# A change to a kernel

A Trainium2 kernel in raw Bass. Each change is traced through the code before it is run; then its result is given, and at the end why.

## The inputs

From the reference program:

~~~python
D_MODEL = 1024
BATCH = 1
SEQ = 512
DEPTH = 1
CTX_LEN = 256
GRID_W = 64
D_SSD = 1024
SSD_HEAD_DIM = 64
SSD_HEADS = D_SSD // SSD_HEAD_DIM
SSD_GROUPS = 4
SSD_HPG = SSD_HEADS // SSD_GROUPS
SSD_STATE = 128
SSD_CONV = 5
SSD_CHUNK = 128
D_CONV = 1024
SC_WIDTH = 3
D_MIX = D_SSD + D_CONV
XBC_DIM = D_SSD + 2 * SSD_GROUPS * SSD_STATE
IN_COLS = D_SSD + XBC_DIM + 2 * SSD_HEADS + 3 * D_CONV
PEER_HEADS = 8
PEER_N_KEYS = 128
PEER_N_EXPERTS = PEER_N_KEYS * PEER_N_KEYS
PEER_TOPK = 16
PEER_QUERY_DIM = 256
PEER_HALF = PEER_QUERY_DIM // 2
PEER_BLOCK = 128
N_MOD = 6
EPS = 1e-6
kernel_name = "hymba_ssd_shortconv_peer_prefix_block"
_drawn_inputs = setup_inputs
def setup_inputs(seed: int = 0) -> dict:
    key = jax.random.key(seed)
    ks = jax.random.split(key, 24)
    nrm = lambda k, shape, s: jax.random.normal(k, shape, jnp.float32) * s
    gain = lambda k, n: 1.0 + nrm(k, (DEPTH, n), 0.05)
    u = jax.random.uniform(ks[10], (DEPTH, 2, SSD_HEADS), jnp.float32)
    dt0 = jnp.exp(u * (np.log(0.1) - np.log(0.001)) + np.log(0.001)).astype(jnp.float32)
    dt_bias = dt0 + jnp.log(-jnp.expm1(-dt0))
    a_log = jnp.log(jax.random.uniform(ks[11], (DEPTH, 2, SSD_HEADS), jnp.float32, 1.0, 16.0))
    return {
        'x': nrm(ks[0], (BATCH, SEQ, D_MODEL), 1.0),
        'c': nrm(ks[1], (BATCH, D_MODEL), 1.0),
        'ctx': nrm(ks[2], (BATCH, CTX_LEN, D_MODEL), 1.0),
        'c_ctx': nrm(ks[3], (D_MODEL,), 1.0),
        'w_ada': nrm(ks[4], (DEPTH, D_MODEL, N_MOD * D_MODEL), 0.5 * D_MODEL ** -0.5),
        'b_ada': nrm(ks[5], (DEPTH, N_MOD * D_MODEL), 0.02),
        'g_pre_mix': gain(ks[6], D_MODEL),
        'g_post_mix': gain(ks[7], D_MODEL),
        'g_pre_ffn': gain(ks[8], D_MODEL),
        'g_post_ffn': gain(ks[9], D_MODEL),
        'w_in': nrm(ks[12], (DEPTH, D_MODEL, IN_COLS), D_MODEL ** -0.5),
        'ssd_conv_w': nrm(ks[13], (DEPTH, SSD_CONV, XBC_DIM), SSD_CONV ** -0.5),
        'ssd_conv_b': nrm(ks[14], (DEPTH, XBC_DIM), 0.02),
        'ssd_dt_bias': dt_bias,
        'ssd_a_log': a_log,
        'ssd_d': 1.0 + nrm(ks[15], (DEPTH, SSD_HEADS), 0.1),
        'ssd_norm_g': gain(ks[16], D_SSD),
        'sc_conv_w': nrm(ks[17], (DEPTH, SC_WIDTH, D_CONV), SC_WIDTH ** -0.5),
        'sc_norm_g': gain(ks[18], D_CONV),
        'w_out': nrm(ks[19], (DEPTH, D_MIX, D_MODEL), D_MIX ** -0.5),
        'peer_w_q': nrm(ks[20], (DEPTH, D_MODEL, PEER_HEADS * PEER_QUERY_DIM), D_MODEL ** -0.5),
        'peer_keys': nrm(ks[21], (DEPTH, PEER_HEADS, 2, PEER_N_KEYS, PEER_HALF), PEER_HALF ** -0.5),
        'peer_u': nrm(ks[22], (DEPTH, PEER_N_EXPERTS, D_MODEL), D_MODEL ** -0.5),
        'peer_v': nrm(ks[23], (DEPTH, PEER_N_EXPERTS, D_MODEL), D_MODEL ** -0.5),
    }
def setup_inputs(seed=0):
    import zlib
    import numpy as np
    out = dict(_drawn_inputs(seed))
    spreads = {}
    factors = {'g_post_ffn': 3.797}
    for name, (base, spread) in spreads.items():
        noise = np.random.default_rng([zlib.crc32(name.encode()), seed]).standard_normal(out[name].shape)
        drawn = base * np.exp(spread * noise) if base else spread * noise
        out[name] = __import__('jax').numpy.asarray(drawn.astype(out[name].dtype))
    for name, factor in factors.items():
        out[name] = (out[name] * factor).astype(out[name].dtype)
    return out
~~~

## The kernel

This version passes the check below. Parts that the changes do not touch are left out, as marked.

~~~python
from contextlib import ExitStack
import concourse.bass as bass
from concourse import mybir
F32 = mybir.dt.float32
U32 = mybir.dt.uint32
ALU = mybir.AluOpType
ACT = mybir.ActivationFunctionType
AX = mybir.AxisListType.X
P = 128
EPS = 1e-6
KB = 256
CONV_K, SC_K = 5, 3
TOP = 16
NBANK = 8
GRID = 64
TINY = -3.0e38
def build(nc, x, c, ctx_in, c_ctx, w_ada, b_ada, g_pre_mix, g_post_mix, g_pre_ffn, g_post_ffn, w_in,
          conv_w, conv_b, dt_bias, a_log, d_skip, ssd_norm_g, sc_conv_w, sc_norm_g, w_out, w_q, keys,
          u_tab, v_tab, out):
    SEQ, D = x.shape[1], x.shape[2]
    CTX = ctx_in.shape[1]
    KD = D // P
    LT, CT = SEQ // P, CTX // P
    NT = LT + CT
    HEADS = dt_bias.shape[2]
    XBC = conv_w.shape[2]
    NXB = XBC // P
    NX = D // P
    NG = (NXB - NX) // 2
    HPG = HEADS // NG
    HD = D // HEADS
    GW = HPG * HD
    NCTX = NX + NG
    PH, NKEYS = keys.shape[1], keys.shape[3]
    NQ = 2 * PH
    NE = PH * TOP
    O_XBC, O_DT = D, D + XBC
    O_GB = O_DT + 2 * HEADS
    O_GC, O_V = O_GB + D, O_GB + 2 * D
    WCOL = 256
    WRING = 4
# ... lines 42 to 57 left out
    SCHED = [("x", 0), ("x", 1)]
    n_proj = 0
    def add_proj():
        nonlocal n_proj
        if n_proj < len(projs):
            SCHED.append(("proj", n_proj))
            if n_proj and projs[n_proj - 1][0] == "ada2":
                SCHED.append(("adaT", projs[n_proj - 1][1]))
            n_proj += 1
# ... lines 67 to 87 left out
    for kind, n in SCHED:
# ... lines 89 to 96 left out
        elif kind == "r":
            plan += [("rf", *n), ("rb", *n)]
        elif kind == "y" and n[1] % 2 == 0:
            plan.append(("y", n[0], n[1] // 2))
        elif kind == "off":
# ... lines 102 to 115 left out
    with ExitStack() as stack:
        def sb(name, shape, dt=F32):
            return stack.enter_context(nc.sbuf_tensor(name, shape, dt))
        def sem(name):
            return stack.enter_context(nc.semaphore(name))
        arena = sb("arena", [P, 196 * KB])
        def at(kib, *dims):
            n = 1
            for d in dims:
                n *= d
            lo = int(kib * KB)
            v = arena[:, lo:lo + n]
            if len(dims) == 1:
                return v
            names = "abcd"[:len(dims)]
            return v.rearrange(f"p ({' '.join(names)}) -> p {' '.join(names)}", **dict(zip(names, dims)))
# ... lines 132 to 155 left out
        rows = [at(88, D), at(92, D), at(96, D), at(188, D)]
        h2 = at(164, LT, D)
        h2T = at(100, KD, SEQ)
        wqs = [wring[:, n] for n in range(WRING)] + [at(56 + 8 * n, KD, WCOL) for n in range(4)]
# ... lines 160 to 163 left out
        scur = at(156, NQ, NKEYS)
        cand = at(132, PH, TOP * TOP)
        oh1, oh2 = at(140, TOP, TOP), at(141, TOP, TOP)
        vacc = at(188, 2, D)
        gslot = [at(100 + 4 * n, D) for n in range(6)] + [at(180 + 4 * n, D) for n in range(2)]
        NGS = len(gslot)
# ... lines 170 to 172 left out
        A_CW, A_CB, A_NG, A_SG, A_C = 0, 80, 96, 104, 112
        B_SW, B_GPM, B_GQM, B_GPF, B_GQF, B_BA = 0, 24, 32, 40, 48, 56
# ... lines 175 to 182 left out
        SM = [P, 2, NT, HEADS]
# ... lines 184 to 191 left out
        cbm = at(160, 2, NG, P)
        h2c = at(48, D)
        iota_j, iota_i = sb("iota_j", [P, TOP]), sb("iota_i", [P, TOP], mybir.dt.int32)
        def small(half_kib, *dims, dt=F32):
            v = at(half_kib / 2, *dims)
            return v if dt == F32 else v.bitcast(dt)
        sv, si = small(176, NQ, TOP), small(178, NQ, TOP, dt=U32)
        cva, cia = small(182, PH, TOP), small(183, PH, TOP, dt=U32)
        ka, kb = small(192, PH, TOP, dt=U32), small(193, PH, TOP, dt=U32)
        e1, e2 = small(196, PH, TOP), small(197, PH, TOP)
        eidn, gaten = small(198, PH * TOP, dt=U32), small(199, PH, TOP)
        eid, gate = small(104, PH * TOP, dt=U32), small(105, PH * TOP)
        dots, wexp = small(106, PH * TOP), small(107, PH * TOP)
        gsum, ginv = small(194, PH), small(195, PH)
        fss, frs = sb("fss", [P, 1]), sb("frs", [P, 1])
        bank = [stack.enter_context(nc.psum_tensor(f"bank{i}", [P, 512], F32)) for i in range(NBANK)]
# ... lines 208 to 227 left out
        s_xss, s_xr, s_h2 = sem("x1_squares"), sem("x1_root"), sem("h2_ready")
        s_scur, s_cv, s_ge = sem("scores_staged"), sem("candidates_ranked"), sem("gate_exp")
        s_pick, s_eid = sem("experts_picked"), sem("expert_ids_ready")
        s_gsl = [sem(f"row{i}_landed") for i in range(NGS)]
        s_used, s_gelu = sem("row_used"), sem("gelu_ready")
        s_fss, s_froot, s_fin, s_out = sem("out_squares"), sem("out_root"), sem("out_ready"), sem("out_stored")
        s_dve, s_gate, s_pgate = sem("dve_step"), sem("dve_wait_passed"), sem("pool_wait_passed")
        def hT_tile(m, k):
            a, i = (hTl, m) if m < LT else (hTc, m - LT)
            return a[:, k, i * P:(i + 1) * P]
        def bank_of(name):
            return bank[unit[name] % NBANK]
        def claim(name):
            u = unit[name]
            if u >= NBANK:
                nc.tensor.wait_ge(free[u % NBANK], u // NBANK)
            return bank[u % NBANK]
        def filled(ins, name):
            ins.then_inc(full[unit[name] % NBANK], 1)
        def release(ins, name):
            ins.then_inc(free[unit[name] % NBANK], 1)
        def await_read(eng, name):
            u = unit[name]
            eng.wait_ge(free[u % NBANK], u // NBANK + 1)
        def await_filled(eng, name):
            u = unit[name]
            eng.wait_ge(full[u % NBANK], u // NBANK + 1)
        def await_bank(eng, name):
            await_filled(eng, name)
            return bank_of(name)
        loads, users = [], []
        def add_load(w, off, j, user):
            loads.append((w, off, j))
            users.append(user)
# ... lines 262 to 289 left out
        def _(sp):
            rA = [(A_CW, conv_w[0].rearrange("k (c p) -> (k c) p", p=P)),
                  (A_CB, conv_b.rearrange("a (c p) -> (a c) p", p=P)),
                  (A_NG, ssd_norm_g.rearrange("a (c p) -> (a c) p", p=P)),
                  (A_SG, sc_norm_g.rearrange("a (c p) -> (a c) p", p=P)),
                  (A_C, c.rearrange("a (c p) -> (a c) p", p=P)),
                  (A_C + KD, c_ctx.rearrange("(c p) -> c p", p=P))]
            rB = [(B_SW, sc_conv_w[0].rearrange("k (c p) -> (k c) p", p=P)),
                  (B_GPM, g_pre_mix.rearrange("a (c p) -> (a c) p", p=P)),
                  (B_GQM, g_post_mix.rearrange("a (c p) -> (a c) p", p=P)),
                  (B_GPF, g_pre_ffn.rearrange("a (c p) -> (a c) p", p=P)),
                  (B_GQF, g_post_ffn.rearrange("a (c p) -> (a c) p", p=P)),
                  (B_BA, b_ada.rearrange("a (c p) -> (a c) p", p=P))]
            for dst, srcs in ((rowA, rA), (rowB, rB)):
                for r, src in srcs:
                    sp.dma_start(dst[r:r + src.shape[0], :], src).then_inc(s_rows, 16)
            for n, (w, off, j) in enumerate(loads):
                if n >= WRING:
                    user = users[n - WRING]
                    if isinstance(user, int):
                        sp.wait_ge(s_wused, user)
                    else:
                        await_filled(sp, user)
                src = w[:, off + j * WCOL:off + (j + 1) * WCOL].rearrange("(k p) n -> p k n", p=P)
                sp.dma_start(wring[:, n % WRING], src).then_inc(s_w[n % WRING], 16)
            await_filled(sp, ("wo", 3, 1, 1))
            for n in range(WRING, 2 * WRING):
                src = w_q[0][:, n * WCOL:(n + 1) * WCOL].rearrange("(k p) n -> p k n", p=P)
                sp.dma_start(wqs[n], src).then_inc(s_wq[n - WRING], 16)
        @block.gpsimd
        def _(pool):
# ... lines 321 to 323 left out
            nc.gpsimd.memset(ones[:], 1.0).then_inc(s_cst2, 1)
            nc.gpsimd.iota(iota_i[:], pattern=[[1, TOP]], base=0, channel_multiplier=0).then_inc(s_cst2, 1)
            pool.wait_ge(s_cst2, 5)
            nc.gpsimd.affine_select(out=ident[:], in_=ident[:], compare_op=ALU.not_equal, fill=1.0, base=0,
# ... lines 328 to 333 left out
            for kind, n in SCHED:
                if kind == "r":
# ... lines 336 to 339 left out
                    for d, tri in enumerate((upper, lower)):
                        if b >= 2:
                            await_filled(pool, (("rf", "rb")[d], (b - 2) // NG, (b - 2) % NG))
                        nc.gpsimd.tensor_tensor(
# ... lines 344 to 346 left out
                            ALU.mult).then_inc(s_atri, 1)
                elif kind == "proj" and projs[n][0] == "gb":
                    ct = projs[n][1]
                    await_read(pool, ("gb", ct))
# ... lines 351 to 365 left out
            def tile(t, first):
                pool.wait_ge(s_eid, t + 1)
                nc.gpsimd.sem_inc(s_pgate, 1)
                for half, tab in enumerate((u_tab[0], v_tab[0])):
                    for k in range(NE):
                        n = half * NE + k
                        if not (first and n < NGS):
                            pool.wait_ge(s_used, t * (2 * NE) + n - NGS + 1)
                            nc.gpsimd.sem_inc(s_pgate, 1)
                        nc.gpsimd.indirect_dma_start(
                            gslot[n % NGS], None, tab, bass.IndirectOffsetOnAxis(eid[:, k:k + 1], 0)
                        ).then_inc(s_gsl[n % NGS], 16)
            tile(0, True)
# ... lines 379 to 381 left out
        def _(pe):
            mm, tr = nc.tensor.matmul, nc.tensor.transpose
            def weights(n):
                pe.wait_ge(s_w[n % WRING], 16 * (n // WRING + 1))
                return wring[:, n % WRING]
# ... lines 387 to 390 left out
            def ada(name, first, lhs, rows_):
                ps = claim(name)
                for i in range(2):
                    w = weights(first + i)
                    for k in range(KD):
                        last = mm(ps[0:rows_, i * WCOL:(i + 1) * WCOL], lhs(k), w[:, k, :],
                                  start=(k == 0), stop=(k == KD - 1))
                    if i == 0:
                        last.then_inc(s_wused, 1)
                filled(last, name)
# ... lines 401 to 417 left out
            def project_T(name, w, j, hT, n):
                ps = claim(name)
                for k in range(KD):
                    last = mm(ps[:, 0:n], w[:, k, j * P:(j + 1) * P], hT[:, k, :],
                              start=(k == 0), stop=(k == KD - 1))
                filled(last, name)
                return last
# ... lines 425 to 463 left out
            NA = NT * HEADS
# ... lines 465 to 469 left out
            def proj(n):
                kind, ct = projs[n]
                if kind == "ada2":
                    ada((kind, ct), proj_load[kind, ct], lambda k: cs[:, :, k], 2)
                else:
                    project_T((kind, ct), weights(proj_load[kind, ct]), ct % 2, hTl, SEQ)
            def step(k):
                d, m = steps[k]
                pe.wait_ge(s_xst, k + 1)
                for h in range(2):
                    ps = claim(("st", k, h))
                    for g in range(2):
                        gg = 2 * h + g
                        last = mm(ps[:, g * GW:(g + 1) * GW], Bt[:, m, gg * P:(gg + 1) * P],
                                  xst[:, k % 2, gg * GW:(gg + 1) * GW], start=True, stop=True)
                    filled(last, ("st", k, h))
            def c_times_b(m):
                ps = claim(("cb", m))
                for g in range(NG):
                    last = mm(ps[:, g * P:(g + 1) * P], xbl[:, NX + g, m * P:(m + 1) * P],
                              xbl[:, NX + NG + g, m * P:(m + 1) * P], start=True, stop=True)
                filled(last, ("cb", m))
            def decay_sums(mg):
                m, g = mg
                for d, nm in enumerate(("rf", "rb")):
                    ps = claim((nm, m, g))
                    b = m * NG + g
                    pe.wait_ge(s_atri, 2 * b + d + 1)
                    filled(mm(ps[:, :], ones[:], atri[:, (2 * b + d) % 4], start=True, stop=True), (nm, m, g))
# ... lines 499 to 515 left out
            def entering(m):
                await_read(pe, ("st", len(steps) - 1, 1))
                for nm, hs in (("of", hf), ("ob", hb)):
                    for h in range(2):
                        ps = claim((nm, m, h))
                        for g in range(2):
                            gg = 2 * h + g
                            last = mm(ps[:, g * GW:(g + 1) * GW], xbl[:, NX + NG + gg, m * P:(m + 1) * P],
                                      hs[:, m, gg * GW:(gg + 1) * GW], start=True, stop=True)
                        filled(last, (nm, m, h))
            def ada_T(g):
                ps = claim(("ada2T", g))
                await_read(pe, ("ada2", g))
                for j in range(4):
                    last = tr(ps[:, 2 * j:2 * j + 2], mrow2[0:2, j * P:(j + 1) * P], ident[0:2, 0:2])
                filled(last, ("ada2T", g))
# ... lines 532 to 575 left out
            for m in range(LT):
                pe.wait_ge(s_h2, m + 1)
                for h in range(2):
                    ps = claim(("h2T", m, h))
                    for k in range(4):
                        last = tr(ps[:, k * P:(k + 1) * P], h2[:, m, (4 * h + k) * P:(4 * h + k + 1) * P], ident[:])
                    filled(last, ("h2T", m, h))
                await_read(pe, ("h2T", m, 1))
# ... lines 584 to 610 left out
        def _(act):
            A = nc.scalar.activation
# ... lines 613 to 635 left out
                             bias=mod1[:, k, v:v + 1], scale=mod1[:, KD + k, v:v + 1])
                release(last, ("hT", m, 0))
            for ct in range(NXB):
                await_read(act, ("xl", ct))
                A(xbl[:, ct], xbl[:, ct], ACT.Silu).then_inc(s_xb, 1)
                if ct < NCTX:
                    await_read(act, ("xc", ct))
                    A(xbc_c[:, ct], xbc_c[:, ct], ACT.Silu).then_inc(s_xb, 1)
            for hq in range(4):
                for m in range(LT):
                    ps = await_bank(act, ("z", hq, m))
                    release(A(zs[:, m, hq * WCOL:(hq + 1) * WCOL], ps[:, 0:WCOL], ACT.Silu), ("z", hq, m))
            act.wait_ge(s_dtx, 1)
            A(dte, dta, ACT.Exp).then_inc(s_dte, 1)
            act.wait_ge(s_dtx, 2)
            A(dtl, dtu, ACT.Ln).then_inc(s_dtl, 1)
            act.wait_ge(s_vec, 48)
            A(alog[:], alog[:], ACT.Exp).then_inc(s_dtl, 1)
            for m in range(NT):
                ps = await_bank(act, ("xsT", m, 1))
                release(A(xs[:, m, 512:1024], ps[:, :], ACT.Copy), ("xsT", m, 1))
            for m in range(NT):
                ps = await_bank(act, ("bT", m))
                release(A(Bt[:, m, :], ps[:, :], ACT.Copy), ("bT", m))
            act.wait_ge(s_acs, 1)
            A(eacs[:], acs[:], ACT.Exp).then_inc(s_edec, 1)
            A(edec[:], tot, ACT.Exp).then_inc(s_edec, 1)
            A(wst[:], wst[:], ACT.Exp).then_inc(s_edec, 1)
            for kind, n in SCHED:
                if kind == "proj" and projs[n][0] == "gc":
                    ct = projs[n][1]
                    ps = await_bank(act, ("gc", ct))
                    if ct >= 2:
                        await_read(act, ("v", ct - 2))
                    release(A(gcs[:, ct % 2], ps[:, :], ACT.Copy), ("gc", ct))
                elif kind == "proj" and projs[n][0] == "ada2":
                    g = projs[n][1]
                    ps = await_bank(act, ("ada2", g))
                    if g:
                        await_filled(act, ("ada2T", g - 1))
                    release(A(mrow2[0:2, :], ps[0:2, :], ACT.Copy), ("ada2", g))
                elif kind == "r":
                    m, g = n
                    for d, nm in enumerate(("rf", "rb")):
                        await_read(act, (nm, m, g))
                        buf = mdec[:, (2 * (m * NG + g) + d) % 4]
                        A(buf, buf, ACT.Exp).then_inc(s_dec, 1)
            act.wait_ge(s_y, LT)
            for m in range(LT):
                for g in range(NG):
                    A(xst[:, m % 2, g * GW:(g + 1) * GW] if m < 2 else xdt[:, m % 2, g * GW:(g + 1) * GW],
                      zs[:, m, g * GW:(g + 1) * GW], ACT.Square,
                      accum_out=gss[:, m * NG + g:m * NG + g + 1]).then_inc(s_gss, 1)
            act.wait_ge(s_gss, LT * NG)
            A(grs[:], gss[:], ACT.Sqrt, bias=epsc[:, 0:1], scale=1.0 / GW).then_inc(s_groot, 1)
            await_read(act, "scsum")
            A(scss[:], scss[:], ACT.Sqrt, bias=epsc[:, 0:1], scale=1.0 / D).then_inc(s_scr, 1)
            for r in range(4):
                for h in range(2):
                    ps = await_bank(act, ("row", r, h))
                    release(A(rows[r][:, h * 512:(h + 1) * 512], ps[:, :], ACT.Copy), ("row", r, h))
            for m in range(LT):
                for h in range(2):
                    ps = await_bank(act, ("yT", m, h))
                    for k in range(4):
                        kk = 4 * h + k
                        last = A(yT[:, kk, m * P:(m + 1) * P], ps[:, k * P:(k + 1) * P], ACT.Copy,
                                 scale=colA[:, A_NG + kk:A_NG + kk + 1])
                    release(last, ("yT", m, h))
            act.wait_ge(s_scn, 1)
            n = 0
            for nq in range(4):
                for tp in range(2):
                    ps = await_bank(act, ("wo", nq, 1, tp))
                    if n >= 2:
                        await_read(act, ("wo", (n - 2) // 2, 0, n % 2))
                    for i in range(2):
                        m = 2 * tp + i
                        last = A(sBt[:, n % 2, i * WCOL:(i + 1) * WCOL], ps[:, i * WCOL:(i + 1) * WCOL], ACT.Copy,
                                 scale=scss[:, m:m + 1])
                    release(last, ("wo", nq, 1, tp))
                    n += 1
            await_read(act, ("wo", 3, 0, 1))
            for m in range(LT):
                A(h2[:, m], mix[:, m], ACT.Square, accum_out=mss[:, m:m + 1]).then_inc(s_mss, 1)
            act.wait_ge(s_mss, LT)
            A(mrs[:], mss[:], ACT.Sqrt, bias=epsc[:, 0:1], scale=1.0 / D).then_inc(s_mr, 1)
            for q4 in range(NQ // 4):
                ps = await_bank(act, ("kT", q4))
                release(A(kTt[:, 4 * q4:4 * q4 + 4, :].rearrange("p a b -> p (a b)"), ps[:, :], ACT.Copy),
                        ("kT", q4))
            for m in range(LT):
                act.wait_ge(s_x1n, m + 1)
                A(mix[:, m], x1[:, m], ACT.Square, accum_out=xss[:, m:m + 1]).then_inc(s_xss, 1)
            act.wait_ge(s_xss, LT)
            A(xrs[:], xss[:], ACT.Sqrt, bias=epsc[:, 0:1], scale=1.0 / D).then_inc(s_xr, 1)
            def queries(m):
                if m:
                    await_filled(act, ("q", m - 1, 3))
                for h in range(2):
                    ps = await_bank(act, ("h2T", m, h))
                    release(A(h2Tt[:, 4 * h:4 * h + 4, :].rearrange("p k t -> p (k t)"), ps[:, :], ACT.Copy),
                            ("h2T", m, h))
                def copy_q(q4):
                    ps = await_bank(act, ("q", m, q4))
                    if q4 >= 2:
                        await_filled(act, ("qT", m, q4 - 2))
                    elif m:
                        await_filled(act, ("qT", m - 1, q4 + 2))
                    release(A(qt[:, q4 % 2], ps[:, :], ACT.Copy), ("q", m, q4))
                copy_q(0)
                copy_q(1)
                for q4 in range(4):
                    ps = await_bank(act, ("qT", m, q4))
                    if q4 >= 2:
                        await_filled(act, ("s", m, q4 - 2))
                    elif m:
                        await_filled(act, ("s", m - 1, q4 + 2))
                    release(A(qTt[:, q4 % 2].rearrange("p i t -> p (i t)"), ps[:, :], ACT.Copy), ("qT", m, q4))
                    if q4 < 2:
                        copy_q(q4 + 2)
                    ps = await_bank(act, ("s", m, q4))
                    if m and q4 == 0:
                        act.wait_ge(s_pick, m)
                    release(A(scur[:, 4 * q4:4 * q4 + 4, :].rearrange("p i n -> p (i n)"), ps[:, :], ACT.Copy),
                            ("s", m, q4))
                await_read(act, ("s", m, 3))
                nc.scalar.sem_inc(s_scur, 1)
            def gates(m):
                act.wait_ge(s_cv, m + 1)
                A(gaten, gaten, ACT.Exp).then_inc(s_ge, 1)
            queries(0)
            gates(0)
            queries(1)
            for m in range(LT):
                if m + 1 < LT:
                    gates(m + 1)
                act.wait_ge(s_used, m * (2 * NE) + NE)
                A(wexp, dots, ACT.Gelu_apprx_tanh).then_inc(s_gelu, 1)
                if m + 2 < LT:
                    queries(m + 2)
                act.wait_ge(s_fss, m + 1)
                A(frs[:], fss[:], ACT.Sqrt, bias=epsc[:, 0:1], scale=1.0 / D).then_inc(s_froot, 1)
                act.wait_ge(s_fin, m + 1)
                act.dma_start(out[0, m * P:(m + 1) * P, :], vacc[:, 0]).then_inc(s_out, 16)
                act.wait_ge(s_out, 16 * (m + 1))
        @block.vector
        def _(dve):
            V = nc.vector
            count, base = [0], [0]
            def post(ins):
                count[0] += 1
                ins.then_inc(s_dve, 1)
            def settle(back=0):
                dve.wait_ge(s_dve, base[0] + count[0] - back)
            def link(ins):
                post(ins)
                settle()
            def read_link(ins, name):
                release(ins, name)
                await_read(dve, name)
            V.memset(epsc[:], EPS).then_inc(s_dti, 1)
            ps = await_bank(dve, "rowsA")
            release(V.tensor_copy(colA[:], ps[:, 0:P]), "rowsA")
            ps = await_bank(dve, "rowsB")
            read_link(V.tensor_copy(colB[:, 0:nB], ps[:, 0:nB]), "rowsB")
            dve.wait_ge(s_sqrt, 1)
            link(V.reciprocal(rstd[:], rstd[:]))
            for m in range(NT):
                V.tensor_scalar(xin[:, m], xin[:, m], rstd[:, m:m + 1], None, ALU.mult).then_inc(s_xn, 1)
            ps = await_bank(dve, "ada1T")
            read_link(V.tensor_tensor(mod1[:], ps[:, 0:4 * KD].rearrange("p (j v) -> p j v", v=2),
                                      colB[:, B_BA:B_BA + 2 * KD].unsqueeze(2).to_broadcast([P, 2 * KD, 2]),
                                      ALU.add), "ada1T")
            link(V.tensor_scalar(mod1[:, KD:], mod1[:, KD:], 1.0, None, ALU.add))
            V.tensor_tensor(mod1[:, KD:], mod1[:, KD:],
                            colB[:, B_GPM:B_GPM + KD].unsqueeze(2).to_broadcast([P, KD, 2]),
                            ALU.mult).then_inc(s_mod1, 1)
            dve.wait_ge(s_mod1, 1)
            for m in range(NT):
                v = 0 if m < LT else 1
                ps = await_bank(dve, ("hT", m, 1))
                for k in range(4):
                    last = V.tensor_scalar(hT_tile(m, 4 + k), ps[:, k * P:(k + 1) * P],
                                           mod1[:, KD + 4 + k, v:v + 1], mod1[:, 4 + k, v:v + 1], ALU.mult, ALU.add)
                release(last, ("hT", m, 1))
            def rows_of(ap, width):
                return ap.rearrange("p (r w) -> p r w", w=width)
            def tap(dst, src, k, taps, w):
                o = k - taps // 2
                n = dst.shape[-1]
                d = dst[:, :, max(0, -o):n - max(0, o)]
                s = src[:, :, max(0, o):n + min(0, o)]
                return V.scalar_tensor_tensor(out=d, in0=s, scalar=w, in1=d, op0=ALU.mult, op1=ALU.add)
            for ct in range(NXB):
                sides = [(("xl", ct), xbl[:, ct], SEQ, GRID)]
                if ct < NCTX:
                    sides.append((("xc", ct), xbc_c[:, ct], CTX, CTX))
                views = []
                for name, dst, n, wd in sides:
                    ps = await_bank(dve, name)
                    views.append((name, rows_of(dst, wd), rows_of(ps[:, 0:n], wd)))
                for name, d, s in views:
                    post(V.tensor_scalar(d, s, colA[:, A_CW + 2 * NXB + ct:A_CW + 2 * NXB + ct + 1],
                                         colA[:, A_CB + ct:A_CB + ct + 1], ALU.mult, ALU.add))
                for k in (0, 1, 3, 4):
                    for i, (name, d, s) in enumerate(views):
                        settle(len(views) - 1 - (i if k == 4 else 0))
                        w = colA[:, A_CW + k * NXB + ct:A_CW + k * NXB + ct + 1]
                        if k == 4:
                            release(tap(d, s, k, CONV_K, w), name)
                        else:
                            post(tap(d, s, k, CONV_K, w))
            dve.wait_ge(s_vec, 48)
            ps = await_bank(dve, "dt")
            read_link(V.tensor_tensor(dtx, ps[:, 0:NT * 2 * HEADS].rearrange("p (m d h) -> p d m h", m=NT, d=2),
                                 dtb[:].rearrange("p (d h) -> p d h", d=2).unsqueeze(2).to_broadcast(SM), ALU.add),
                      "dt")
            link(V.tensor_scalar(dta, dtx, -1.0, None, ALU.mult))
            link(V.tensor_tensor(dta, dta, dtx, ALU.min))
            V.sem_inc(s_dtx, 1)
            dve.wait_ge(s_dte, 1)
            link(V.tensor_scalar(dtu, dte, 1.0, None, ALU.add))
            V.sem_inc(s_dtx, 1)
            post(V.tensor_scalar(dts[:], dtu, -1.0, None, ALU.add))
            post(V.tensor_scalar(dtx, dtx, 0.0, None, ALU.max))
            settle()
            link(V.tensor_tensor(dts[:], dte, dts[:], ALU.subtract))
            dve.wait_ge(s_dtl, 2)
            link(V.reciprocal(dte, dtu))
            link(V.tensor_tensor(dts[:], dts[:], dte, ALU.mult))
            link(V.tensor_tensor(dts[:], dts[:], dtl, ALU.add))
            link(V.tensor_tensor(dts[:], dts[:], dtx, ALU.add))
            link(V.tensor_scalar(alog[:], alog[:], -1.0, None, ALU.mult))
            link(V.tensor_tensor(adec[:], dts[:], alog[:].rearrange("p (d h) -> p d h", d=2).unsqueeze(2)
                                 .to_broadcast(SM), ALU.mult))
            V.sem_inc(s_a, 1)
            for m in range(NT):
                ps = await_bank(dve, ("xsT", m, 0))
                release(V.tensor_copy(xs[:, m, 0:512], ps[:, :]), ("xsT", m, 0))
            ps = await_bank(dve, "acs")
            NA = NT * HEADS
            flat = "p d m h -> p (d m h)"
            post(V.tensor_copy(acs[:].rearrange(flat), ps[:, 0:2 * NA]))
            read_link(V.tensor_copy(tot.rearrange(flat), ps[:, 2 * NA:4 * NA]), "acs")
            link(V.tensor_tensor(wst[:], tot, acs[:], ALU.subtract))
            V.sem_inc(s_acs, 1)
            dve.wait_ge(s_edec, 3)
            link(V.tensor_tensor(wst[:], wst[:], dts[:], ALU.mult))
            await_read(dve, ("xsT", NT - 1, 1))
            await_read(dve, ("xsT", NT - 1, 0))
            def heads(ap):
                return ap.rearrange("p (h d) -> p h d", d=HD)
            def per_head(ap, n=HEADS):
                return ap.unsqueeze(2).to_broadcast([P, n, HD])
            def scaled_x(k):
                d, m = steps[k]
                if k >= 2:
                    await_filled(dve, ("st", k - 2, 1))
                V.tensor_tensor(heads(xst[:, k % 2]), heads(xs[:, m]), per_head(wst[:, int(d == "b"), m, :]),
                                ALU.mult).then_inc(s_xst, 1)
            def step(k):
                d, m = steps[k]
                di = int(d == "b")
                hs = hf if d == "f" else hb
                order = [s[1] for s in steps if s[0] == d]
                i = order.index(m)
                slots = [1, 0, 1, 2, 3] if d == "f" else [2, 3, 2, 1, 0]
                dst = slots[i]
                for h in range(2):
                    ps = await_bank(dve, ("st", k, h))
                    cols = slice(h * 512, (h + 1) * 512)
                    if i == 0:
                        read_link(V.tensor_copy(hs[:, dst, cols], ps[:, :]), ("st", k, h))
                    else:
                        src = slots[i - 1]
                        link(V.tensor_tensor(heads(hs[:, dst, cols]), heads(hs[:, src, cols]),
                                             per_head(edec[:, di, m, 8 * h:8 * h + 8], 8), ALU.mult))
                        read_link(V.tensor_tensor(hs[:, dst, cols], hs[:, dst, cols], ps[:, :], ALU.add),
                                  ("st", k, h))
            wcol = lambda ct, k: colB[:, B_SW + k * NX + ct:B_SW + k * NX + ct + 1]
# ... lines 917 to 930 left out
            def ada_T(g):
                ps = await_bank(dve, ("ada2T", g))
                j = B_BA + 2 * KD + 4 * g
                release(V.tensor_tensor(modr[:, 4 * g:4 * g + 4], ps[:, 0:8].rearrange("p (j v) -> p j v", v=2)[:, :, 0],
                                        colB[:, j:j + 4], ALU.add), ("ada2T", g))
            def c_times_b(m):
                if m >= 1:
                    await_filled(dve, ("y", m - 1, 1))
                for d in range(2):
                    V.tensor_tensor(heads(xdt[:, d]), heads(xs[:, m]), per_head(dts[:, d, m, :]), ALU.mult) \
                        .then_inc(s_xdt, 1)
                cb = await_bank(dve, ("cb", m)).rearrange("p (g l) -> p g l", g=NG)
                tri_g = lambda tri: tri[:].unsqueeze(1).to_broadcast([P, NG, P])
                post(V.tensor_tensor(cbm[:, 0], cb, tri_g(upper), ALU.mult))
                read_link(V.tensor_tensor(cbm[:, 1], cb, tri_g(lower), ALU.mult), ("cb", m))
            def decay_sums(mg):
# ... lines 947 to 962 left out
            def decay_matrix(mg):
                m, g = mg
                b = m * NG + g
                for d in range(2):
                    buf = mdec[:, (2 * b + d) % 4].rearrange("p (r l) -> p r l", l=P)
                    dve.wait_ge(s_dec, 2 * b + d + 1)
                    V.tensor_tensor(buf, buf, cbm[:, d, g].unsqueeze(1).to_broadcast([P, HPG, P]),
                                    ALU.mult).then_inc(s_m, 1)
            def diagonal_part(mh):
                m, h = mh
                cols = slice(h * 512, (h + 1) * 512)
                link(V.tensor_tensor(heads(yacc[:, cols]), heads(xs[:, m, cols]),
                                     per_head(drow[:, 8 * h:8 * h + 8], 8), ALU.mult))
                ps = await_bank(dve, ("y", m, h))
                read_link(V.tensor_tensor(yacc[:, cols], yacc[:, cols], ps[:, :], ALU.add), ("y", m, h))
            def output(m):
                for di, nm in enumerate(("of", "ob")):
                    for h in range(2):
                        cols = slice(h * 512, (h + 1) * 512)
                        ps = await_bank(dve, (nm, m, h))
                        read_link(V.tensor_tensor(heads(yoff[:, cols]), heads(ps[:, :]),
                                                  per_head(eacs[:, di, m, 8 * h:8 * h + 8], 8), ALU.mult),
                                  (nm, m, h))
                        link(V.tensor_tensor(yacc[:, cols], yacc[:, cols], yoff[:, cols], ALU.add))
                V.tensor_tensor(zs[:, m], zs[:, m], yacc, ALU.mult).then_inc(s_y, 1)
                dve.wait_ge(s_y, m + 1)
            await_read(dve, ("z", 3, LT - 1))
            parts = {"proj": proj, "adaT": ada_T, "x": scaled_x, "step": step, "cb": c_times_b,
                     "r": decay_sums, "m": decay_matrix, "diag": diagonal_part, "out": output}
            for kind, n in SCHED:
                if kind in parts:
                    parts[kind](n)
            dve.wait_ge(s_groot, 1)
            link(V.reciprocal(grs[:], grs[:]))
            for m in range(LT):
                V.tensor_tensor(zs[:, m].rearrange("p (g w) -> p g w", g=NG),
                                zs[:, m].rearrange("p (g w) -> p g w", g=NG),
                                grs[:, m * NG:(m + 1) * NG].unsqueeze(2).to_broadcast([P, NG, GW]),
                                ALU.mult).then_inc(s_yn, 1)
            ps = await_bank(dve, "scsum")
            release(V.tensor_copy(scss[:], ps[:, 0:LT]), "scsum")
            dve.wait_ge(s_scr, 1)
            link(V.reciprocal(scss[:], scss[:]))
            for ct in range(NX):
                last = V.tensor_scalar(scT[:, ct], scT[:, ct], colA[:, A_SG + ct:A_SG + ct + 1], None, ALU.mult)
            last.then_inc(s_scn, 1)
            link(V.tensor_scalar(modr[:, 2 * KD:3 * KD], modr[:, 2 * KD:3 * KD], 1.0, None, ALU.add))
            post(V.tensor_tensor(mod2[:, 0:KD], modr[:, 0:KD], colB[:, B_GQM:B_GQM + KD], ALU.mult))
            post(V.tensor_tensor(mod2[:, KD:2 * KD], modr[:, 3 * KD:4 * KD], colB[:, B_GQF:B_GQF + KD], ALU.mult))
            post(V.tensor_tensor(mod2[:, 2 * KD:3 * KD], modr[:, 2 * KD:3 * KD], colB[:, B_GPF:B_GPF + KD], ALU.mult))
            V.tensor_copy(mod2[:, 3 * KD:4 * KD], modr[:, KD:2 * KD]).then_inc(s_mod2, 1)
            n = 0
            for nq in range(4):
                for tp in range(2):
                    ps = await_bank(dve, ("wo", nq, 0, tp))
                    await_read(dve, ("wo", nq, 1, tp))
                    for i in range(2):
                        m = 2 * tp + i
                        last = V.tensor_tensor(mix[:, m, nq * WCOL:(nq + 1) * WCOL],
                                               ps[:, i * WCOL:(i + 1) * WCOL],
                                               sBt[:, n % 2, i * WCOL:(i + 1) * WCOL], ALU.add)
                    release(last, ("wo", nq, 0, tp))
                    n += 1
            await_read(dve, ("wo", 3, 0, 1))
            dve.wait_ge(s_mr, 1)
            await_read(dve, ("row", 3, 1))
            dve.wait_ge(s_x1, 16)
            link(V.reciprocal(mrs[:], mrs[:]))
            for m in range(LT):
                link(V.scalar_tensor_tensor(out=mix[:, m], in0=mix[:, m], scalar=mrs[:, m:m + 1],
                                            in1=rows[ROW_GT1], op0=ALU.mult, op1=ALU.mult))
                V.tensor_tensor(x1[:, m], x1[:, m], mix[:, m], ALU.add).then_inc(s_x1n, 1)
            dve.wait_ge(s_xr, 1)
            link(V.reciprocal(xrs[:], xrs[:]))
            for m in range(LT):
                link(V.scalar_tensor_tensor(out=h2[:, m], in0=x1[:, m], scalar=xrs[:, m:m + 1],
                                            in1=rows[ROW_SC2], op0=ALU.mult, op1=ALU.mult))
                V.tensor_tensor(h2[:, m], h2[:, m], rows[ROW_SH2], ALU.add).then_inc(s_h2, 1)
            def top16(vals, out_v, out_i, lists):
                back = len(lists) - 1
                V.sem_inc(s_gate, 1)
                for j in lists:
                    post(V.max(out_v[:, j, 0:8], vals[:, j]))
                for j in lists:
                    settle(back)
                    V.sem_inc(s_gate, 1)
                    post(V.max_index(out_i[:, j, 0:8], out_v[:, j, 0:8], vals[:, j]))
                for j in lists:
                    settle(back)
                    V.sem_inc(s_gate, 1)
                    post(V.match_replace(vals[:, j], out_v[:, j, 0:8], vals[:, j], TINY))
                for j in lists:
                    settle(back)
                    V.sem_inc(s_gate, 1)
                    post(V.max(out_v[:, j, 8:16], vals[:, j]))
                for j in lists:
                    settle(back)
                    V.sem_inc(s_gate, 1)
                    post(V.max_index(out_i[:, j, 8:16], out_v[:, j, 8:16], vals[:, j]))
                settle()
            sq2 = [P, TOP, TOP]
            jrow = iota_j[:].unsqueeze(1).to_broadcast(sq2)
            def pick_head(h):
                top16(scur, sv, si, (2 * h, 2 * h + 1))
                c3 = cand[:, h].rearrange("p (a b) -> p a b", a=TOP)
                link(V.tensor_tensor(c3, sv[:, 2 * h].unsqueeze(2).to_broadcast(sq2),
                                     sv[:, 2 * h + 1].unsqueeze(1).to_broadcast(sq2), ALU.add))
                top16(cand, cva, cia, (h,))
                post(V.tensor_scalar(ka[:, h], cia[:, h], 4, None, ALU.logical_shift_right))
                post(V.tensor_scalar(kb[:, h], cia[:, h], TOP - 1, None, ALU.bitwise_and))
                settle(1)
                post(V.tensor_tensor(oh1, ka[:, h].unsqueeze(2).to_broadcast(sq2), jrow, ALU.is_equal))
                settle(1)
                post(V.tensor_tensor(oh2, kb[:, h].unsqueeze(2).to_broadcast(sq2), jrow, ALU.is_equal))
                settle(1)
                post(V.tensor_tensor(oh1, oh1, si[:, 2 * h].unsqueeze(1).to_broadcast(sq2), ALU.mult))
                settle(1)
                post(V.tensor_tensor(oh2, oh2, si[:, 2 * h + 1].unsqueeze(1).to_broadcast(sq2), ALU.mult))
                settle(1)
                post(V.tensor_reduce(e1[:, h], oh1, AX, ALU.add))
                settle(1)
                post(V.tensor_reduce(e2[:, h], oh2, AX, ALU.add))
                settle()
            def pick_end(t):
                V.tensor_tensor(gaten, cva, cva[:, :, 0:1].to_broadcast([P, PH, TOP]),
                                ALU.subtract).then_inc(s_cv, 1)
                link(V.scalar_tensor_tensor(out=e1, in0=e1, scalar=float(NKEYS), in1=e2,
                                            op0=ALU.mult, op1=ALU.add))
                post(V.tensor_copy(eidn, e1.rearrange("p h k -> p (h k)")))
                dve.wait_ge(s_ge, t + 1)
                link(V.tensor_reduce(gsum, gaten, AX, ALU.add))
                link(V.reciprocal(ginv, gsum))
                V.tensor_tensor(gaten, gaten, ginv.unsqueeze(2).to_broadcast([P, PH, TOP]),
                                ALU.mult).then_inc(s_pick, 1)
                dve.wait_ge(s_pick, t + 1)
            def experts(t, more):
                post(V.tensor_copy(eid, eidn))
                post(V.tensor_copy(gate, gaten.rearrange("p h k -> p (h k)")))
                V.tensor_copy(h2c, h2[:, bass.ds(t, 1), :].rearrange("p a d -> p (a d)")).then_inc(s_eid, 1)
                dve.wait_ge(s_eid, t + 1)
                if more:
                    dve.wait_ge(s_scur, t + 2)
                for k in range(NE):
                    s = k % NGS
                    if more and k and k % TOP == 0:
                        pick_head(k // TOP - 1)
                    dve.wait_ge(s_gsl[s], t * (2 * NE // NGS * 16) + 16 * (k // NGS + 1))
                    V.tensor_tensor_reduce(gslot[s], gslot[s], h2c, 1.0, 0.0, ALU.mult, ALU.add,
                                           dots[:, k:k + 1]).then_inc(s_used, 1)
                if more:
                    pick_head(PH - 1)
                    pick_end(t + 1)
                dve.wait_ge(s_gelu, t + 1)
                link(V.tensor_tensor(wexp, wexp, gate, ALU.mult))
                for k in range(NE):
                    n = NE + k
                    s = n % NGS
                    dve.wait_ge(s_gsl[s], t * (2 * NE // NGS * 16) + 16 * (n // NGS + 1))
                    a = vacc[:, k % 2]
                    if k < 2:
                        V.tensor_scalar(a, gslot[s], wexp[:, k:k + 1], None, ALU.mult).then_inc(s_used, 1)
                    else:
                        dve.wait_ge(s_used, t * (2 * NE) + n - 1)
                        V.scalar_tensor_tensor(out=a, in0=gslot[s], scalar=wexp[:, k:k + 1], in1=a,
                                               op0=ALU.mult, op1=ALU.add).then_inc(s_used, 1)
                dve.wait_ge(s_used, t * (2 * NE) + 2 * NE)
                link(V.tensor_tensor(vacc[:, 0], vacc[:, 0], vacc[:, 1], ALU.add))
                V.tensor_tensor_reduce(vacc[:, 1], vacc[:, 0], vacc[:, 0], 1.0, 0.0, ALU.mult, ALU.add,
                                       fss[:]).then_inc(s_fss, 1)
                dve.wait_ge(s_froot, t + 1)
                link(V.reciprocal(frs[:], frs[:]))
                link(V.scalar_tensor_tensor(out=vacc[:, 0], in0=vacc[:, 0], scalar=frs[:, 0:1],
                                             in1=rows[ROW_GT2], op0=ALU.mult, op1=ALU.mult))
                V.tensor_tensor(vacc[:, 0], vacc[:, 0], x1[:, bass.ds(t, 1), :].rearrange("p a d -> p (a d)"),
                                ALU.add).then_inc(s_fin, 1)
            PER_TILE = 5 * (NQ + PH) + 9 * PH + 10
            dve.wait_ge(s_scur, 1)
            for h in range(PH):
                pick_head(h)
            pick_end(0)
            start = count[0]
            count[0] = 0
            with dve.Fori(0, LT - 1) as t:
                base[0] = t * PER_TILE + start
                experts(t, True)
                assert count[0] == PER_TILE, count[0]
            base[0] = (LT - 1) * PER_TILE + start
            count[0] = 0
            experts(LT - 1, False)
_INS = ["x", "c", "ctx", "c_ctx", "w_ada", "b_ada", "g_pre_mix", "g_post_mix", "g_pre_ffn", "g_post_ffn",
        "w_in", "ssd_conv_w", "ssd_conv_b", "ssd_dt_bias", "ssd_a_log", "ssd_d", "ssd_norm_g",
        "sc_conv_w", "sc_norm_g", "w_out", "peer_w_q", "peer_keys", "peer_u", "peer_v"]
def kernel(**inputs):
    import numpy as np
    import concourse.bacc as bacc
    from concourse.bass_utils import run_bass_kernel_spmd
    nc = bacc.Bacc("TRN2", target_bir_lowering=False, num_devices=1)
    arrays, args = {}, []
    for name in _INS:
        a = np.ascontiguousarray(inputs[name])
        arrays[f"in_{name}"] = a
        args.append(nc.dram_tensor(f"in_{name}", a.shape, mybir.dt.from_np(a.dtype), kind="ExternalInput").ap())
    out = nc.dram_tensor("out", inputs["x"].shape, F32, kind="ExternalOutput").ap()
    build(nc, *args, out)
    r = run_bass_kernel_spmd(nc, [arrays], core_ids=[0])
    return r.results[0]["out"]
~~~

## The check

Each version is built for the chip and then run in the instruction-level simulator with its race detector on. The run must end, and the outputs must be finite and agree with the reference within bounds. A version can fail by a data race, a semaphore race, a deadlock, NaN or inf, wrong values, a read of memory that it has not written, or a refusal by the build. The simulator fills memory that was never written with NaN and refuses most reads of bytes that still belong to an earlier tile.

## Change 1, to the kernel above

~~~diff
--- before.py
+++ after.py
@@ -1096,28 +1096,29 @@
                                 ALU.mult).then_inc(s_pick, 1)
                 dve.wait_ge(s_pick, t + 1)
             def experts(t, more):
-                post(V.tensor_copy(eid, eidn))
                 post(V.tensor_copy(gate, gaten.rearrange("p h k -> p (h k)")))
-                V.tensor_copy(h2c, h2[:, bass.ds(t, 1), :].rearrange("p a d -> p (a d)")).then_inc(s_eid, 1)
-                dve.wait_ge(s_eid, t + 1)
+                link(V.tensor_copy(h2c, h2[:, bass.ds(t, 1), :].rearrange("p a d -> p (a d)")))
                 if more:
                     dve.wait_ge(s_scur, t + 2)
                 for k in range(NE):
                     s = k % NGS
-                    if more and k and k % TOP == 0:
-                        pick_head(k // TOP - 1)
+                    if more and k and k % (2 * NE // PH) == 0:
+                        pick_head(k // (2 * NE // PH) - 1)
                     dve.wait_ge(s_gsl[s], t * (2 * NE // NGS * 16) + 16 * (k // NGS + 1))
                     V.tensor_tensor_reduce(gslot[s], gslot[s], h2c, 1.0, 0.0, ALU.mult, ALU.add,
                                            dots[:, k:k + 1]).then_inc(s_used, 1)
-                if more:
-                    pick_head(PH - 1)
-                    pick_end(t + 1)
                 dve.wait_ge(s_gelu, t + 1)
                 link(V.tensor_tensor(wexp, wexp, gate, ALU.mult))
                 for k in range(NE):
                     n = NE + k
                     s = n % NGS
+                    if more and k in PICKS:
+                        pick_head(PH // 2 - 1 + PICKS.index(k))
+                    if more and k == NE - 4:
+                        pick_end(t + 1)
                     dve.wait_ge(s_gsl[s], t * (2 * NE // NGS * 16) + 16 * (n // NGS + 1))
+                    if more and k == NE - 1:
+                        V.tensor_copy(eid, eidn).then_inc(s_eid, 1)
                     a = vacc[:, k % 2]
                     if k < 2:
                         V.tensor_scalar(a, gslot[s], wexp[:, k:k + 1], None, ALU.mult).then_inc(s_used, 1)
@@ -1135,11 +1136,13 @@
                                              in1=rows[ROW_GT2], op0=ALU.mult, op1=ALU.mult))
                 V.tensor_tensor(vacc[:, 0], vacc[:, 0], x1[:, bass.ds(t, 1), :].rearrange("p a d -> p (a d)"),
                                 ALU.add).then_inc(s_fin, 1)
+            PICKS = [n * NE // (PH // 2 + 2) for n in range(PH // 2 + 1)]
             PER_TILE = 5 * (NQ + PH) + 9 * PH + 10
             dve.wait_ge(s_scur, 1)
             for h in range(PH):
                 pick_head(h)
             pick_end(0)
+            V.tensor_copy(eid, eidn).then_inc(s_eid, 1)
             start = count[0]
             count[0] = 0
             with dve.Fori(0, LT - 1) as t:
~~~

### Trace

**Step 1. The hunks, in order.**
- Head of `experts`: the `eid` copy leaves. The `gate` copy stays a `post`. The `h2c` copy becomes a `link` on `s_dve` instead of an `s_eid` increment, and DVE's wait on `s_eid` goes.
- First expert loop: `pick_head` runs at k a multiple of `2 * NE // PH`. It touches `scur`, `sv`, `si`, `cand`, `cva`, `cia`, `ka`, `kb`, `oh1`, `oh2`, `e1`, `e2`.
- Between the loops: `pick_head(PH - 1)` and `pick_end(t + 1)` are removed. That removes `s_cv` and `s_pick` increments and a wait on `s_ge` from this place.
- Second loop: `pick_head` at `PICKS`, `pick_end(t + 1)` at k = NE - 4, and the `eid` copy with an `s_eid` increment at k = NE - 1.
- Setup: `PICKS` is defined, and a first `eid` copy with an `s_eid` increment follows `pick_end(0)`.

**Step 2. Trip counts and heads.** NE = 128 and PH = 8. `2 * NE // PH` is 32, so the first loop picks at k = 32, 64, 96, heads 0, 1, 2. `PICKS` is `[n * 128 // 6 for n in range(5)]` = 0, 21, 42, 64, 85. The heads there are 3 + index: 3, 4, 5, 6, 7. Each head is picked once, and `pick_end` comes at k = 124, after head 7. `PICKS` is assigned before `experts` is first called, so the name resolves.

**Step 3. Does PER_TILE still match?** The constant ends in + 10. Old single steps: eid, gate, four in `pick_end` (e1, eidn, gsum, ginv), the wexp product, and three in the tail: 10. New: gate, h2c, the same four, one, three: 10. The `eid` copies increment `s_eid`, not `s_dve`. The assertion holds, and `base[0]` stays right in every trip.

**Step 4. Does the earlier `eid` overwrite hit gathers still reading offsets?** At k = 127, n = 255 and s = 7. The preceding wait is `dve.wait_ge(s_gsl[s], t * 512 + 16 * 32)`, which is the full total of slot 7 for tile t. Every k before it waited for its own gather, so slots 0 to 6 have reached n = 254 and below. With all 256 gathers landed (a DMA's full 16 means its data has landed, as the Trainium skill's "DMA: Bandwidth & Descriptors" states), their offsets have been read. This access is ordered.

**Step 5. Is the right `eidn` copied?** `post(V.tensor_copy(eidn, ...))` in `pick_end` is followed by `link(V.tensor_reduce(gsum, ...))`, whose settle covers both. The copy at k = 127 comes after k = 124, and the copy before the loop comes after `pick_end(0)`. Both read settled data. The next write of `eidn` follows DVE waits on next-tile gathers, which Pool issues only after `s_eid`, so the copy is complete by then.

**Step 6. Semaphore values on Pool.** `tile(t, ...)` waits for `s_eid` at t + 1. The copy before the loop gives 1; trips t = 0, 1, 2 give 2, 3, 4. Tile 3 waits for 4. With `s_eid` now raised before n = 255 is used, can a new gather overwrite a slot? For tile t + 1 and n = 0, the wait is `(t + 1) * 256 - 7` on `s_used`, reached when n = 248, slot 0's last user, is done. For n = 7 it is (t + 1) * 256, after n = 255. That closes the slot question.

**Step 7. `gate` and `h2c`.** `gate` is rewritten only at the head of `experts`, after the preceding tile's wexp product was linked. The later `pick_end` writes `gaten`, which is separate. `h2c` is settled before its first reader. The prior tile's readers are covered by the wait on `s_used` at `t * 256 + 256`. Neither yields a fault.

**Step 8. Do picks interleaved with accumulation share bytes?** `vacc` spans 188 to 196 KiB. Row slots span 100 to 124 and 180 to 188. The pick scratch sits in 88 to 92, 96 to 100, 132 to 142 and 156 to 164. The small weights lie at 52 to 54. There is no overlap among these.

**Step 9. What depended on the removed `pick_end`?** Its first instruction ends in `.then_inc(s_cv, 1)`. The waiter is ScalarE's `gates(m)`: `act.wait_ge(s_cv, m + 1)`. The diff changes no line of ScalarE, whose loop reads:

`if m + 1 < LT: gates(m + 1)`
`act.wait_ge(s_used, m * (2 * NE) + NE)`
`A(wexp, dots, ACT.Gelu_apprx_tanh).then_inc(s_gelu, 1)`

Thus ScalarE passes `gates(m + 1)` before it issues the Gelu of tile m. With m = 0, `gates(1)` waits for `s_cv` at 2.

**Step 10. Who raises `s_cv` to 2?** `pick_end(0)` raises it to 1. `pick_end(1)` raises it to 2, and now runs in `experts(0, True)` at k = 124 of the second loop. Before that loop stands `dve.wait_ge(s_gelu, t + 1)`, here `s_gelu` at 1. The only increment of `s_gelu` is the Gelu behind `gates(1)`.

The cycle is closed: DVE waits for `s_gelu` = 1, and ScalarE waits for `s_cv` = 2, which DVE issues later in its own order. Before the change, `pick_end(t + 1)` stood ahead of the `s_gelu` wait and opened it.

**Step 11. Can another path break the cycle?** ScalarE's waits are in program order, and `gates(0)` has consumed only the value 1. Pool raises neither semaphore: after its initial eight row gathers it continues until `s_used` stops at 128. The last rows it can issue are n up to 135, and then it waits for a use of n = 128. All three engines stand still in tile 0.

**Step 12. Does anything fail earlier?** The first loop of tile 0 runs heads 0 to 2 after `dve.wait_ge(s_scur, t + 2)`, which `queries(1)` supplies before ScalarE reaches `gates(1)`. ScalarE's rewrite of `scur` in `queries(2)` lies behind the stuck wait. The reordered accesses up to that point are ordered, by steps 4 to 8.

**Step 13. Weighing.** The cycle between `s_gelu` and `s_cv` is certain on every schedule, in the first trip. No race or build fault was found ahead of it. The forecast is a deadlock in tile 0, with VectorE before the wexp product and ScalarE in `gates(1)`.

Verdict before the run: it deadlocks (chance of passing: 2 in 100).

### Result

The version deadlocked.

~~~text
DeadlockException: Deadlock detected!
simulate(): machine quiescent with 9 timeline(s) still parked — deadlock:
  Core 0: ACT waits for DVE, DVE waits for ACT.
  The program has branches, so an instruction said to be still to come may never run.
  Core 0: ACT is stuck at I-6357 (Activation, kernel.py:766): candidates_ranked (Sem168) is 1 and must be >= 2. DVE I-9860 (TensorTensor, kernel.py:1087) would add 1, but comes 567 instructions after I-8688, where DVE is stuck.
  Core 0: DVE is stuck at I-8688 (TensorTensor, kernel.py:1111): gelu_ready (Sem181) is 0 and must be >= 1. ACT I-6359 (Activation, kernel.py:774) would add 1, but comes 2 instructions after I-6357, where ACT is stuck; 3 more instructions would add to it.
  Core 0: PE is stuck at I-5613 (EventSemaphore, just before kernel.py:595): bank5_free (Sem113) is 33 and must be >= 34. ACT I-6364 (Activation, kernel.py:737) would add 1, but comes 5 instructions after I-6357, where ACT is stuck; 3 more instructions would add to it.
  Core 0: SP is stuck at I-10590 (EventSemaphore, just after kernel.py:318): barrier_Pool_Activation_PE_DVE_SP_release (Sem97) is 0 and must be >= 1. PL I-10593 (EventSemaphore) would add 4, but comes 1392 instructions after I-976, where PL is stuck.
  Core 0: PL is stuck at I-976 (Event
~~~

## Trying a fix

Steps 9 and 10 found it: ACT at line 766 has candidates_ranked 1 of 2, DVE at line 1111 gelu_ready 0 of 1. The message is cut at Pool. Gelu of tile m must precede `gates(m + 1)`, which must still precede `queries(m + 2)`, waiting for its `s_pick`.

~~~diff
--- before.py
+++ after.py
@@ -769,8 +769,8 @@
             queries(1)
             for m in range(LT):
+                act.wait_ge(s_used, m * (2 * NE) + NE)
+                A(wexp, dots, ACT.Gelu_apprx_tanh).then_inc(s_gelu, 1)
                 if m + 1 < LT:
                     gates(m + 1)
-                act.wait_ge(s_used, m * (2 * NE) + NE)
-                A(wexp, dots, ACT.Gelu_apprx_tanh).then_inc(s_gelu, 1)
                 if m + 2 < LT:
                     queries(m + 2)
~~~

Gelu of tile m now needs only the first 128 uses, so VectorE reaches `pick_end(m + 1)` and opens `gates(m + 1)`, then `queries(m + 2)` through `s_pick`. Both engines meet in one order: gelu, gates, scores, root, store. Each semaphore total and PER_TILE is unchanged. The remaining risk is a race hidden behind the deadlock, chiefly the early `eid` write or gathers of the next tile; steps 4 to 8 found them ordered. Chance of passing: 88 in 100.

The patched version passed the check.

The run confirms that the patched version ends and is correct in the simulator; it was not run on a chip. The swap cures the cycle and changes no count. `queries(m + 2)` now starts only once `pick_end(m + 1)` has raised `s_cv` at k = 124, so that it can overlap only the last four rows of the second loop, and it still precedes the Sqrt that DVE awaits. By the printed waits it could follow the store. "Both engines meet in one order" is false: DVE waits for `s_froot` before the scores.

## Why change 1 failed

The rule comes from the code: each engine passes its waits in program order, so an increment that stands behind a wait cannot help to open that wait. In the passing kernel, `pick_end(t + 1)` stood before the Gelu wait and so made ScalarE's order, `gates(m + 1)` ahead of the Gelu, safe.

A chip would be harmed too: the Trainium skill's "Debugging Trainium Hangs" lists an unsatisfiable set of semaphore waits as a cause of hangs.

The trace in hindsight. The forecast was right. Steps 9 and 10 decided it: the values that they pair are those of the message. Recounted: the ten single steps in `PER_TILE`, `PICKS` at 0, 21, 42, 64, 85, the slot waits 249 and 256 for t = 0, and Pool's last row n = 135 all hold. The result confirms the stop in tile 0. It does not itself test the `eid` handover at k = 127 of steps 4 to 6, which is not reached here; the patched version keeps those lines and passed in the simulator. Steps 9 and 10 rest on printed lines. Step 11's statement that Pool raises neither semaphore rests in part on left-out Pool lines; the message names only DVE and ScalarE instructions as the ones that would raise them.

To carry over. When a block that raises a semaphore is moved past a wait on its engine, find each waiter of that semaphore on the other engines and check whether it stands before the increment that the wait needs, directly or through a further engine.
